# A change to a kernel

A Trainium2 kernel in raw Bass. Each change is traced through the code before it is run; then its result is given, and at the end why.

## The inputs

From the reference program:

~~~python
D_MODEL = 1024
BATCH = 1
SEQ = 512
DEPTH = 1
GRID_W = 64
WIN_H_MAX = 8
WIN_W = 16
ATTN_HEADS = 8
ATTN_HEAD_DIM = 64
ATTN_WIDTH = ATTN_HEADS * ATTN_HEAD_DIM
DN_HEADS = 4
DN_HEAD_DIM = 128
DN_WIDTH = DN_HEADS * DN_HEAD_DIM
DN_CONV = 5
DN_CHUNK = 64
D_MIX = ATTN_WIDTH + DN_WIDTH
IN_COLS = 3 * ATTN_WIDTH + 4 * DN_WIDTH + 4 * DN_HEADS
N_GROUPS = 8
EXPERTS_PER_GROUP = 8
N_EXPERTS = N_GROUPS * EXPERTS_PER_GROUP
TOP_K_IN_GROUP = 2
D_EXPERT = D_MODEL // 4
MOE_BLOCK = 256
EPS = 1e-6
ML_HEADS = 4
ML_HEAD_DIM = 256
ML_W = ML_HEADS * ML_HEAD_DIM
ML_CHUNK = 64
SC_W = D_MODEL
CONV_K = 3
SB_HEADS = 16
SB_HEAD_DIM = 64
SB_W = SB_HEADS * SB_HEAD_DIM
SB_BLOCK = 128
N_BRANCH = 3
D_FF = 4 * D_MODEL
SPLIT_SIZES = (ML_W, ML_W, ML_W, ML_W, ML_HEADS, ML_HEADS,
               SC_W, SC_W, SC_W,
               SB_W, SB_W, SB_W,
               D_MODEL, D_MODEL, D_MODEL)
N_IN = sum(SPLIT_SIZES)
_drawn_inputs = setup_inputs
def setup_inputs(seed=0):
    out = dict(first_inputs(seed))
    for name, value in second_inputs(seed + 1).items():
        if name != "x":
            out[name + "_2"] = value
    return out
def setup_inputs(seed=0):
    import zlib
    import numpy as np
    out = dict(_drawn_inputs(seed))
    spreads = {}
    factors = {'ln1_g': 2.751,
     'attn_q_norm_g': 3.846,
     'attn_k_norm_g': 4.367,
     'attn_out_norm_g': 11.996,
     'dn_out_norm_g': 5.118,
     'ln2_g': 3.954,
     'router_group_b': 6.877,
     'router_expert_b': 4.398,
     'ml_norm_g_2': 149.328,
     'norm_mlp_g_2': 10.296,
     'norm_final_g_2': 23.435,
     'conv_w_2': 2.881,
     'w_sc_proj_2': 2.892,
     'w_sb_proj_2': 4.328}
    for name, (base, spread) in spreads.items():
        noise = np.random.default_rng([zlib.crc32(name.encode()), seed]).standard_normal(out[name].shape)
        drawn = base * np.exp(spread * noise) if base else spread * noise
        out[name] = __import__('jax').numpy.asarray(drawn.astype(out[name].dtype))
    for name, factor in factors.items():
        out[name] = (out[name] * factor).astype(out[name].dtype)
    return out
~~~

## The kernel

This version passes the check below. Parts that the changes do not touch are left out, as marked.

~~~python
from contextlib import contextmanager
import numpy as np
import concourse.bass as bass
from concourse import mybir
F32 = mybir.dt.float32
F32R = mybir.dt.float32r
I32 = mybir.dt.int32
U32 = mybir.dt.uint32
ALU = mybir.AluOpType
ACT = mybir.ActivationFunctionType
X_AXIS = mybir.AxisListType.X
P = 128
T = 512
TT = T // P
D = 1024
# ... lines 16 to 29 left out
HS, DS = 16, 64
# ... lines 31 to 35 left out
BIG = 1e30
# ... lines 37 to 49 left out
CONSTS = ("ident", "le", "ge", "lt", "gt", "diag16", "ones")
# ... lines 51 to 55 left out
def build(nc, x_in, cols_in, rows_in, consts_in, bias_in, w_in, w_ab, w_out, w_router, w_gate, w_up, w_down,
# ... lines 57 to 60 left out
    for i in range(3 * BANK):
        h = nc.alloc_semaphore(f"local{i}")
# ... lines 63 to 66 left out
    def local(name):
        k = len(stages)
        i = used.get(k, 0)
        used[k] = i + 1
        num = banks[k % 3][i]
        if num in holders:
            nc.release_semaphore(holders[num])
        holders[num] = nc.alloc_semaphore(name, num=num)
        return holders[num]
# ... lines 76 to 82 left out
    o_a = o_x + TT * D * 4
# ... lines 84 to 86 left out
    o_w = o_p + 4608
    end = 229344
    KB = 1024
    def at(name, offset, shape, dt=F32):
        size = int(np.prod(shape[1:])) * 4
        assert offset % 32 == 0 and offset + size <= end, (name, offset, size, end)
        return nc.alloc_sbuf_tensor_at(name, shape, dt, offset=offset)
# ... lines 94 to 105 left out
    PS = nc.alloc_psum_tensor("PS", [P, 8, 512], F32)
    const = {n: consts[:, i, :] for i, n in enumerate(CONSTS)}
    ident, ones = const["ident"], const["ones"]
# ... lines 109 to 112 left out
    def middle(ap, n):
        return ap.rearrange("p (a f) -> p a f", a=1).broadcast_to([P, n, ap.shape[-1]])
# ... lines 115 to 120 left out
    passed = {n: sem(f"{n}_passed") for n in ("sp", "pe", "pool")}
# ... lines 122 to 127 left out
    class Steps:
# ... lines 129 to 134 left out
        def wait(self, n=None):
            self.eng.wait_ge(self.sem, self.n if n is None else n)
# ... lines 137 to 163 left out
    def split_hi(act, u, u_reg, uses, wide=False):
# ... lines 165 to 173 left out
        nc.scalar.activation(parts(u, wide)[0], raw[:, raw_slot(u), :], ACT.Copy).then_inc(hi_ready, 1)
    def split_lo(dve, u, u_reg, wide=False):
# ... lines 176 to 178 left out
        hi, lo = parts(u, wide)
        nc.vector.tensor_tensor(lo, raw[:, raw_slot(u), :], hi.bitcast(F32),
                                ALU.subtract).then_inc(lo_ready, 1)
# ... lines 182 to 256 left out
        add_stage(sp=sp_part, pe=pe_part, act=act_part, dve=dve_part, **({"pool": pool_part} if pool_part else {}))
    def slabs(w, c0, n):
        return [w[:, c0 + UC * j:c0 + UC * (j + 1)] for j in range(n)]
    def transposes(tag, src_tile, gain, n_c=KT, dst_hi=act_hi, dst_lo=act_lo, dst_f32=None, bank=0):
# ... lines 261 to 267 left out
        def act_part(act, st):
            for c in range(n_c):
# ... lines 270 to 272 left out
                nc.scalar.activation(dst, PS[:, bank + c % 8, :], ACT.Copy, scale=g).then_inc(s_h, 1)
# ... lines 274 to 328 left out
        for tt in range(TT):
# ... lines 330 to 346 left out
    add_stage(sp=first_sp, act=first_act, dve=first_dve, pe=lambda pe: pe.wait_ge(s_load, 7 * 16), pool=first_pool)
# ... lines 348 to 369 left out
    def attention():
# ... lines 371 to 380 left out
        s_pt, s_pts, s_av, s_o = local("a_pt"), local("a_pts"), local("a_av"), local("a_o")
        N = HA * TT
        def pe_part(pe):
# ... lines 384 to 397 left out
            def values(u):
# ... lines 399 to 405 left out
                last.then_inc(s_av, 1)
# ... lines 407 to 419 left out
        def act_part(act, st):
            def copy(u):
                act.wait_ge(s_pt, u + 1)
                if u >= DEEP:
                    act.wait_ge(s_av, u - DEEP + 1)
                nc.scalar.activation(probT[:, u % DEEP, :, :].rearrange("p a b -> p (a b)"), PS[:, 4 + u % 2, :], ACT.Copy).then_inc(s_pts, 1)
            def exponentials(u):
                act.wait_ge(s_max, u + 1)
                if u >= DEEP:
                    act.wait_ge(s_pt, u - DEEP + 1)
                nc.scalar.activation(prob[:, u % DEEP, :], logit[:, u % DEEP, :], ACT.Exp, bias=nmx[:, u:u + 1],
                                     accum_out=rsum[:, u:u + 1]).then_inc(s_exp, 1)
# ... lines 432 to 439 left out
        def dve_part(dve, st):
            def head_out(h):
                dve.wait_ge(s_exp, TT * (h + 1))
                st.then(nc.vector.reciprocal(rinv[:, TT * h:TT * (h + 1)], rsum[:, TT * h:TT * (h + 1)]))
                dve.wait_ge(s_av, TT * (h + 1))
# ... lines 445 to 449 left out
            for u in range(N):
# ... lines 451 to 455 left out
                st.then(nc.vector.tensor_tensor_reduce(
                    out=logit[:, u % DEEP, :], in0=PS[:, u % DEEP, :],
                    in1=attn_bias[:, h, k0:k0 + GH, :].rearrange("p r c -> p (r c)"),
                    scale=1.0, scalar=-3e38, op0=ALU.add, op1=ALU.max, accum_out=mx[:, u:u + 1]))
# ... lines 460 to 481 left out
    ab = at("ab", o_s, [P, TT, 16])
    def small_product(tag, w_f32, w_hi, w_lo, w_rows, n, dst):
        landed = (small_uses.index(tag) + 1) * 16
        s_wh, s_wl, s_p, s_r = local(f"{tag}_wh"), local(f"{tag}_wl"), local(f"{tag}_p"), local(f"{tag}_r")
        def act_part(act, st):
            act.wait_ge(s_small, landed)
            nc.scalar.activation(w_hi[:, :, :], w_f32[:, :, :], ACT.Copy).then_inc(s_wh, 1)
        def dve_part(dve, st):
            dve.wait_ge(s_wh, 1)
            nc.vector.tensor_tensor(w_lo[:, :, :], w_f32[:, :, :], w_hi[:, :, :].bitcast(F32), ALU.subtract).then_inc(s_wl, 1)
# ... lines 492 to 525 left out
    def conv_stage():
        s_pads, s_c, s_g0, s_g1 = local("pads"), local("cv_c"), local("cv_g0"), local("cv_g1")
# ... lines 528 to 530 left out
        def convolve(dve, st, j):
# ... lines 532 to 534 left out
            for w in range(1, CONV):
                for i in tiles:
# ... lines 537 to 541 left out
                    else:
                        last.then_inc(s_c, 1)
# ... lines 544 to 555 left out
        def act_also(act, st, j, left):
            if j == 0:
                act.wait_ge(s_g0, 1)
                nc.scalar.activation(rates[:, :], row("a_log", 8), ACT.Exp).then_inc(s_g1, 1)
                nc.scalar.activation(t_c[:, :, :], t_b[:, :, :], ACT.Exp, scale=-1.0).then_inc(s_g1, 1)
                act.wait_ge(s_g1, 2)
                nc.scalar.activation(t_c[:, :, :], t_c[:, :, :], ACT.Ln, bias=1.0).then_inc(s_g1, 1)
                nc.scalar.activation(beta[:, :, :], ab[:, :, 8:16], ACT.Sigmoid).then_inc(s_g1, 1)
            elif j >= 2:
                for i in (2 * (j - 2), 2 * (j - 2) + 1):
                    act.wait_ge(s_c, i + 1)
# ... lines 567 to 573 left out
    def to_tokens():
        s_t, s_c = local("dt_t"), local("dt_c")
        def pe_part(pe):
            for kind in range(3):
                for tt in range(TT):
                    u = kind * TT + tt
                    if u >= 8:
                        pe.wait_ge(s_c, u - 7)
# ... lines 582 to 584 left out
        def act_part(act, st):
            for u in range(3 * TT):
                act.wait_ge(s_t, u + 1)
                dst = (dq_tok, dk_tok, dv_tok)[u // TT]
                nc.scalar.activation(dst[:, u % TT, :], PS[:, u % 8, :], ACT.Copy).then_inc(s_c, 1)
# ... lines 590 to 606 left out
    def grams():
# ... lines 608 to 620 left out
                last = nc.tensor.matmul(PS[:, 6, tt * 8 + 4:tt * 8 + 8], const["ge"], g[:, tt, 4:8], start=True, stop=True)
            last.then_inc(s_g, 1)
        def act_part(act, st):
            for b in range(8):
                act.wait_ge(s_g, b + 1)
                dst = (KK, KQ)[b // 4]
                nc.scalar.activation(dst[:, b % 4, :], PS[:, b % 6, :], ACT.Copy).then_inc(s_gc, 1)
# ... lines 628 to 652 left out
    def delta_batch(d, pair):
# ... lines 654 to 680 left out
        def pe_part(pe):
            for hb in range(2):
                pe.wait_ge(s_tg, hb + 1)
                nc.tensor.matmul(PS[:, 6 + hb, :], ones, flat(vT, hb), start=True, stop=True).then_inc(s_gr, 1)
# ... lines 685 to 721 left out
        def take(eng, st, who, s, hb):
            products, takers, banks = STEPS[s]
            eng.wait_ge(s_mm, 2 * s + hb + 1)
            for (by, dst, how), b in zip(takers, banks):
# ... lines 726 to 729 left out
                if by == "act":
                    nc.scalar.activation(out, ps, ACT.Copy).then_inc(s_ea, 1)
# ... lines 732 to 735 left out
                else:
                    nc.vector.scalar_tensor_tensor(dst[:, hb, :, :], ps.rearrange("p (a b) -> p a b", b=P), -1.0,
                                                   middle(ident, TT), ALU.mult, ALU.add).then_inc(s_ev, 1)
# ... lines 739 to 753 left out
        def act_part(act, st):
            for hb in range(2):
                act.wait_ge(s_raw, hb + 1)
                nc.scalar.activation(flat(dec, hb), flat(dec, hb), ACT.Exp, scale=-1.0).then_inc(s_exp, 1)
            for hb in range(2):
                act.wait_ge(s_raw, 3 + hb)
                nc.scalar.activation(flat(qkT, hb), flat(qkT, hb), ACT.Exp).then_inc(s_exp, 1)
                nc.scalar.activation(flat(qeT, hb), PS[:, 6 + hb, :], ACT.Exp).then_inc(s_exp, 1)
            act.wait_ge(s_raw, 6)
            nc.scalar.activation(eglast[:, dh[0]:dh[1] + 1, :], glast[:, dh[0]:dh[1] + 1, :], ACT.Exp).then_inc(s_exp, 1)
            nc.scalar.activation(kdsc[:, dh[0]:dh[1] + 1, :], kdsc[:, dh[0]:dh[1] + 1, :], ACT.Exp).then_inc(s_exp, 1)
# ... lines 765 to 768 left out
        def dve_part(dve, st):
            nc_v = nc.vector
            for hb in range(2):
                nc_v.tensor_tensor(vT[:, hb, :, :], middle(const[incl], TT), bc(g[:, :, dh[hb]]), ALU.mult).then_inc(s_tg, 1)
# ... lines 773 to 784 left out
            for hb in range(2):
# ... lines 786 to 793 left out
                nc_v.tensor_tensor(flat(lo_m, hb), flat(lo_m, hb), flat(pw, hb), ALU.subtract).then_inc(s_prep, 1)
            for hb in range(2):
                nc_v.tensor_tensor(kdsc[:, dh[hb], :], glast[:, dh[hb], :], gc[:, :, dh[hb]], ALU.subtract).then_inc(s_raw, 1)
# ... lines 797 to 801 left out
            for n, tt in enumerate(order):
                for hb in range(2):
                    if n:
                        dve.wait_ge(s_pv, 2 * (n - 1) + hb + 1)
                        nc_v.tensor_tensor(vnew[:, hb, :], u_m[:, hb, tt, :], PS[:, 3 * hb, 0:P], ALU.subtract).then_inc(s_vn, 1)
# ... lines 807 to 822 left out
    def beta_exp():
        s_e = local("be_e")
        def act_part(act, st):
            nc.scalar.activation(t_a[:, :, :], gc[:, :, :], ACT.Exp).then_inc(s_e, 1)
        def dve_part(dve, st):
            dve.wait_ge(s_e, 1)
# ... lines 829 to 838 left out
    def gate_z():
        s_z = local("gz")
        def act_part(act, st):
            nc.scalar.activation(dn_z[:, :, :], z_tok[:, :, :], ACT.Silu).then_inc(s_z, 1)
        def dve_part(dve, st):
            dve.wait_ge(s_z, 1)
# ... lines 845 to 849 left out
    def split_into(tag, src, hi, lo):
        s_h = local(f"{tag}_h")
        def act_part(act, st):
            for c in range(0, KT, 2):
                nc.scalar.activation(hi[:, c:c + 2, :], src[:, c:c + 2, :], ACT.Copy).then_inc(s_h, 1)
# ... lines 855 to 882 left out
    both = at("both", o_b + 13 * KB, [P, TT, NE])
# ... lines 884 to 896 left out
    def route():
        s_i, s_e0, s_e1, s_c, s_p = local("rt_i"), local("rt_e0"), local("rt_e1"), local("rt_c"), local("rt_p")
# ... lines 899 to 907 left out
        def act_part(act, st):
            act.wait_ge(s_e0, 1)
            nc.scalar.activation(eg, tmp8, ACT.Exp).then_inc(s_e1, 1)
            act.wait_ge(s_e0, 2)
            nc.scalar.activation(e21, den, ACT.Exp).then_inc(s_e1, 1)
        def dve_part(dve, st):
# ... lines 914 to 924 left out
            V.tensor_tensor(tmp8, G, bc8(gmax), ALU.subtract).then_inc(s_e0, 1)
# ... lines 926 to 935 left out
            V.tensor_tensor(den, v2, v1, ALU.subtract).then_inc(s_e0, 1)
# ... lines 937 to 946 left out
            V.tensor_tensor(both[:, :, :], onehot[:, 0, :, :], onehot[:, 1, :, :], ALU.add).then_inc(s_c, 1)
# ... lines 948 to 977 left out
        def pe_part(pe):
            pe.wait_ge(s_c, 1)
            for tt in range(TT):
# ... lines 981 to 983 left out
                nc.tensor.matmul(o, const["lt"], both[:, tt, :], start=(tt == 0), stop=True)
            for tt in range(TT):
                last = nc.tensor.matmul(PS[:, 6, 0:NE], ones, both[:, tt, :], start=(tt == 0), stop=(tt == TT - 1))
# ... lines 987 to 989 left out
    tok_hi = at("tok_hi", o_a, [P, TT, D], F32R)
    tok_lo = at("tok_lo", o_a + 16 * KB, [P, TT, D], F32R)
# ... lines 992 to 994 left out
    def select():
        s_h, s_first = local("sl_h"), local("sl_first")
        def act_part(act, st):
            for tt in range(TT):
                nc.scalar.activation(tok_hi[:, tt, :], xn2[:, tt, :], ACT.Copy).then_inc(s_h, 1)
        def dve_part(dve, st):
            for tt in range(TT):
                dve.wait_ge(s_h, tt + 1)
                nc.vector.tensor_tensor(tok_lo[:, tt, :], xn2[:, tt, :], tok_hi[:, tt, :].bitcast(F32), ALU.subtract)
# ... lines 1004 to 1014 left out
    def sort_tokens():
        s_b, s_e = local("so_b"), local("so_e")
        def pool_part(pool, st):
            nc.gpsimd.memset(sorted_h[:, :, SLOTS:SLOTS + blk], 0.0)
        def pe_part(pe):
            for u in range(2 * KT):
                c, half = divmod(u, 2)
                if u >= 8:
                    pe.wait_ge(s_e, u - 7)
                for tt in range(TT):
                    for k, src in enumerate((tok_hi, tok_lo)):
# ... lines 1026 to 1028 left out
        def act_part(act, st):
            for u in range(2 * KT):
                c, half = divmod(u, 2)
                act.wait_ge(s_b, u + 1)
                nc.scalar.activation(sorted_h[:, c, half * 512:(half + 1) * 512], PS[:, u % 8, :], ACT.Copy,
                                     scale=col("ln2_i", c)).then_inc(s_e, 1)
        add_stage(pool=pool_part, pe=pe_part, act=act_part)
    sort_tokens()
    st_hi = at("st_hi", o_a, [P, 2, KT, P], F32R)
    st_lo = at("st_lo", o_a + 8 * KB, [P, 2, KT, P], F32R)
    y_sb = at("y_sb", o_a + 16 * KB, [P, 4, D])
# ... lines 1040 to 1047 left out
    def experts():
# ... lines 1049 to 1051 left out
        s_z, s_stat, s_silu, s_hid, s_tr, s_hh, s_hl = (local("ex_" + n) for n in ("z", "stat", "silu", "hid", "tr", "hh", "hl"))
        s_ya, s_yd = sem("ex_ya"), sem("ex_yd")
        s_cp = local("ex_cp")
# ... lines 1055 to 1080 left out
        last = At(NE // BODY, 0)
        def sp_part(sp):
            def store(e, slot, before, filled):
# ... lines 1084 to 1086 left out
                if filled is not None:
# ... lines 1088 to 1091 left out
            def body(a):
                for k, w in enumerate((w_gate, w_up)):
# ... lines 1094 to 1112 left out
        def pool_part(pool, st):
            nc.gpsimd.memset(st_hi[:, :, :, blk:P].bitcast(F32), 0.0)
            nc.gpsimd.memset(st_lo[:, :, :, blk:P].bitcast(F32), 0.0).then_inc(s_z, 1)
            def body(a):
# ... lines 1117 to 1124 left out
                nc.gpsimd.tensor_tensor(st_lo[:, b, :, 0:blk], src, st_hi[:, b, :, 0:blk].bitcast(F32), ALU.subtract).then_inc(s_stat, 1)
            each(pool, body)
        def turn(pe, e, b, had_one):
# ... lines 1128 to 1130 left out
            for j in range(2):
                i = nc.tensor.transpose(PS[:, 2, j * P:(j + 1) * P], hid[:, b, j * P:(j + 1) * P], ident)
            i.then_inc(s_tr, 1)
        def down(pe, e, b, s, u, had_two):
# ... lines 1135 to 1140 left out
            for half in range(2):
                c = slice(half * 512, (half + 1) * 512)
                for j in range(2):
                    for k, (x_, w_) in enumerate(((hT_hi, h), (hT_hi, l), (hT_lo, h))):
# ... lines 1145 to 1147 left out
        def pe_part(pe):
            pe.wait_ge(s_z, 1)
            def product(a, k):
# ... lines 1151 to 1154 left out
                for c in range(KT):
                    for m, (x_, w_) in enumerate(((st_hi, h), (st_hi, l), (st_lo, h))):
# ... lines 1157 to 1174 left out
        def act_hid(act, a):
# ... lines 1176 to 1179 left out
            nc.scalar.activation(hT_hi[:, b, :, :].rearrange("p j n -> p (j n)"), PS[:, 2, 0:DE], ACT.Copy).then_inc(s_hh, 1)
        def y_out(eng, a, half, s_y):
# ... lines 1182 to 1185 left out
            c = slice(half * 512, (half + 1) * 512)
            src, dst = PS[0:blk, 3 + 2 * b + half, :], y_sb[0:blk, slot, c]
            (nc.scalar.activation(dst, src, ACT.Copy) if half == 0 else nc.vector.tensor_copy(dst, src)).then_inc(s_y, 1)
# ... lines 1189 to 1206 left out
        def dve_hid(dve, a):
            b = (a.p - 1) % 2
            dve.wait_ge(s_hh, a.e)
            nc.vector.tensor_tensor(hT_lo[:, b, :, :].rearrange("p j n -> p (j n)"), PS[:, 2, 0:DE],
                                    hT_hi[:, b, :, :].rearrange("p j n -> p (j n)").bitcast(F32), ALU.subtract).then_inc(s_hl, 1)
# ... lines 1212 to 1230 left out
        add_stage(sp=sp_part, pool=pool_part, pe=pe_part, act=act_part, dve=dve_part)
    experts()
    ov_w = at("ov_w", o_w + 8 * KB, [P, 3, UNIT])
    ov_st = at("ov_st", o_a, [P, KT, blk])
# ... lines 1235 to 1237 left out
    ov_y = at("ov_y", o_a + 16 * KB, [P, D])
    def extra_blocks():
        s_w, s_st, s_gu, s_si, s_hi2, s_tr, s_ht, s_dn, s_y, s_yo = (
# ... lines 1241 to 1248 left out
        def sp_part(sp):
# ... lines 1250 to 1253 left out
            def body(k):
# ... lines 1255 to 1257 left out
                for i, w in enumerate((w_gate, w_up)):
# ... lines 1259 to 1261 left out
                sp.wait_ge(s_y, k + 1)
# ... lines 1263 to 1275 left out
        def pe_part(pe):
            def body(k):
# ... lines 1278 to 1286 left out
                for j in range(2):
                    last = nc.tensor.transpose(PS[:, 2, j * blk:(j + 1) * blk], ov_h[0:blk, j * P:(j + 1) * P], ident[0:blk, 0:blk])
# ... lines 1289 to 1298 left out
        def act_part(act, st):
            def body(k):
# ... lines 1301 to 1303 left out
                nc.scalar.activation(ov_hT[:, :, 0:blk], PS[:, 2, 0:2 * blk].rearrange("p (j n) -> p j n", j=2), ACT.Copy).then_inc(s_ht, 1)
            each(act, body)
        def dve_part(dve, st):
            def body(k):
# ... lines 1308 to 1311 left out
                nc.vector.tensor_copy(ov_y[0:blk, :].rearrange("p (a b) -> p a b", a=2), PS[0:blk, 3:5, :]).then_inc(s_y, 1)
            each(dve, body)
        stage_no = len(stages)
        add_stage(sp=sp_part, pool=pool_part, pe=pe_part, act=act_part, dve=dve_part)
# ... lines 1316 to 1336 left out
        add_stage(sp=sp_part, pool=pool_part, dve=dve_part)
# ... lines 1338 to 1373 left out
    def ml_out(eng, st, j, ps):
        k, j = divmod(j, 4)
        if k < 2:
            return nc.scalar.activation((mq, mk)[k][:, 2 * j:2 * j + 2, :], ps, ACT.Copy)
        if k == 2:
            return nc.scalar.activation(v_aug[:, :, j, 0:DM], ps, ACT.Copy)
        return nc.scalar.activation(so[:, :, j * DM:(j + 1) * DM], ps, ACT.Sigmoid)
    dense("ml", slabs(w_in2, C_Q, 16), ["feature"] * 8 + ["token"] * 8, ml_out, "act", loaded=RAW)
    ri = at("ri", o_a, [P, T])
    rlf = at("rlf", o_a + 2 * KB, [P, T])
    rz = at("rz", o_a + 4 * KB, [P, T])
    rcum = at("rcum", o_a + 6 * KB, [P, T])
    rR = at("rR", o_a + 8 * KB, [P, T])
    rm = at("rm", o_a + 10 * KB, [P, T])
    sel4 = at("sel4", o_a + 12 * KB, [P, HM, P])
    def ml_rows():
        s_a, s_e, s_l, s_t, s_r, s_b, s_f = (local("mr_" + n) for n in ("a", "e", "l", "t", "r", "b", "f"))
        def pool_part(pool, st):
            nc.gpsimd.memset(v_aug[:, :, :, DM:VA], 1.0)
        def dve_part(dve, st):
            V = nc.vector
            st.then(V.tensor_tensor(gt[:, :, :], gt[:, :, :], middle(row("b_if", 8), TT), ALU.add))
            V.scalar_tensor_tensor(lt[:, :, :], gt[:, :, HM:2 * HM], -1.0, gt[:, :, HM:2 * HM], ALU.mult, ALU.max).then_inc(s_a, 1)
            st(V.memset(rz[0:HM, :], 0.0))
            st(V.tensor_copy(sel4[0:HM, :, :], ident[0:HM, 0:HM].rearrange("p (h m) -> p h m", m=1).broadcast_to([HM, HM, P])))
            dve.wait_ge(s_e, 2)
            V.scalar_tensor_tensor(lf[:, :, :], gt[:, :, HM:2 * HM], 0.0, lt[:, :, :], ALU.min, ALU.subtract).then_inc(s_l, 1)
# ... lines 1401 to 1404 left out
            st.then(V.tensor_tensor(ri[0:HM, :], ri[0:HM, :], rcum[0:HM, :], ALU.subtract))
# ... lines 1406 to 1414 left out
            V.tensor_tensor(wst[:, :, :], ucol[:, :, :], rlast[:, :, :], ALU.subtract).then_inc(s_r, 1)
        def act_part(act, st):
            act.wait_ge(s_a, 1)
            nc.scalar.activation(lt[:, :, :], lt[:, :, :], ACT.Exp, scale=-1.0).then_inc(s_e, 1)
            act.wait_ge(s_e, 1)
            nc.scalar.activation(lt[:, :, :], lt[:, :, :], ACT.Ln, bias=1.0).then_inc(s_e, 1)
            act.wait_ge(s_b, 2)
            for h in range(HM):
                nc.scalar.activation(Rb[:, h, :], PS[:, 2 + h, :], ACT.Copy).then_inc(s_f, 1)
            act.wait_ge(s_r, 2)
            nc.scalar.activation(wst[:, :, :], wst[:, :, :], ACT.Exp)
            nc.scalar.activation(emcol[:, :, :], emcol[:, :, :], ACT.Exp, scale=-1.0)
        def pe_part(pe):
            pe.wait_ge(s_l, 1)
            for b, src in enumerate((gt, lf)):
                for tt in range(TT):
                    last = nc.tensor.transpose(PS[0:HM, b, tt * P:(tt + 1) * P], src[:, tt, 0:HM], ident)
            last.then_inc(s_t, 1)
            pe.wait_ge(s_r, 1)
            for b, src in enumerate((ri, rm)):
                for tt in range(TT):
                    last = nc.tensor.transpose(PS[:, 6, b * 16 + tt * HM:b * 16 + (tt + 1) * HM], src[0:HM, tt * P:(tt + 1) * P], ident[0:HM, 0:HM])
# ... lines 1437 to 1442 left out
    def ml_keys():
        s_t, s_c = local("mk_t"), local("mk_c")
        def pe_part(pe):
            for u in range(TT * HM):
                tt, h = divmod(u, HM)
                if u >= 7:
                    pe.wait_ge(s_c, u - 6)
                for k in range(2):
                    last = nc.tensor.transpose(PS[:, u % 7, k * P:(k + 1) * P], mk[:, 2 * h + k, tt * P:(tt + 1) * P], ident)
                last.then_inc(s_t, 1)
        def act_part(act, st):
            for u in range(TT * HM):
                tt, h = divmod(u, HM)
                act.wait_ge(s_t, u + 1)
                nc.scalar.activation(kw[:, tt, h * DM:(h + 1) * DM], PS[:, u % 7, 0:DM], ACT.Copy, scale=wst[:, tt, h:h + 1]).then_inc(s_c, 1)
        add_stage(pe=pe_part, act=act_part)
    ml_keys()
    y_tok = at("y_tok", o_a, [P, TT, D])
    cst = at("cst", o_a + 16 * KB, [P, 2, 2, VA])
    sT = at("sT", o_a + 24 * KB, [P, 2, TT, P])
    abc = at("abc", o_a + 28 * KB, [P, 2, TT - 1, P])
    SC = DM ** -0.5
    def ml_pair(pair):
        tag = f"m{pair}_"
        s_sc, s_wi, s_ex, s_sT, s_q, s_num, s_cu, s_cs, s_y = (local(tag + n) for n in ("sc", "wi", "ex", "sT", "q", "num", "cu", "cs", "y"))
        heads = (2 * pair, 2 * pair + 1)
        def pe_part(pe):
            for hb, h in enumerate(heads):
                for i in range(TT):
                    s = slice(i * P, (i + 1) * P)
# ... lines 1473 to 1475 left out
            for c in range(TT):
                for hb, h in enumerate(heads):
                    pe.wait_ge(s_sT, hb + 1)
                    if c:
                        pe.wait_ge(s_q, hb + 1)
                        pe.wait_ge(s_cs, 2 * (c - 1) + hb + 1)
                        pe.wait_ge(s_y, 2 * (c - 1) + hb + 1)
# ... lines 1483 to 1488 left out
                if c < TT - 1:
                    for hb, h in enumerate(heads):
# ... lines 1491 to 1494 left out
        def act_part(act, st):
            for hb, h in enumerate(heads):
                for c in range(1, TT):
                    i = nc.scalar.activation(abc[:, hb, c - 1, :], Rb[:, h, c * P:(c + 1) * P], ACT.Exp, scale=-1.0, bias=rlast[:, c - 1, h:h + 1])
                i.then_inc(s_ex, 1)
                act.wait_ge(s_wi, hb + 1)
                nc.scalar.activation(flat(sT, hb), flat(sT, hb), ACT.Exp, scale=-1.0).then_inc(s_ex, 1)
        def dve_part(dve, st):
            V = nc.vector
            for hb, h in enumerate(heads):
                for i in range(TT):
                    last = V.tensor_scalar(sT[:, hb, i, :], Rb[:, h, i * P:(i + 1) * P], ucol[:, i, h:h + 1], 0.0, ALU.subtract, ALU.max)
                last.then_inc(s_wi, 1)
            for hb, h in enumerate(heads):
                dve.wait_ge(s_ex, 2 * hb + 2)
                st.then(V.tensor_tensor(sT[:, hb, :, :], sT[:, hb, :, :], middle(const["le"], TT), ALU.mult))
# ... lines 1511 to 1513 left out
                V.scalar_tensor_tensor(mq[:, 2 * h:2 * h + 2, P:T], mq[:, 2 * h:2 * h + 2, P:T], SC, middle(a, 2),
                                       ALU.mult, ALU.mult).then_inc(s_q, 1)
            for c in range(TT):
                if c < TT - 1:
                    for hb, h in enumerate(heads):
# ... lines 1519 to 1528 left out
                for hb, h in enumerate(heads):
# ... lines 1530 to 1534 left out
                    s = slice(h * DM, (h + 1) * DM)
                    V.scalar_tensor_tensor(y_tok[:, c, s], PS[:, 2 + hb, 0:DM], d, so[:, c, s], ALU.mult, ALU.mult).then_inc(s_y, 1)
# ... lines 1537 to 1552 left out
    def merge_with(sig, first, split=False):
        def out_fn(dve, st, j, ps):
            s = slice(2 * j, 2 * j + 2)
# ... lines 1556 to 1563 left out
            return nc.vector.tensor_tensor(act_lo[:, s, :], merged[:, s, :], act_hi[:, s, :].bitcast(F32), ALU.subtract)
# ... lines 1565 to 1568 left out
    bqT = at("bqT", o_w, [P, KT, T])
    bkT = at("bkT", o_w + 16 * KB, [P, KT, T])
    bv_tok = at("bv_tok", o_b, [P, TT, D])
    sig_b = at("sig_b", o_b + 16 * KB, [P, KT, T])
    def branches():
        s_pad = local("br_pad")
        parts_of = []
        def part(w, c0, n, mode, by, fn, hi=act_hi, lo=act_lo):
            parts_of.extend((src, mode, by, hi, lo, fn, j) for j, src in enumerate(slabs(w, c0, n)))
        def two(j):
            return slice(2 * j, 2 * j + 2)
        def scb_out(dve, st, j, ps):
            V = nc.vector
            tiles = (2 * j, 2 * j + 1)
            if j == 0:
                dve.wait_ge(s_pad, 1)
            for c in tiles:
                st(V.tensor_scalar(sc_c[:, c, :], sc_z[:, c, 0:T], col("conv2", 3 * c), None, ALU.mult))
            for w in (1, 2):
                for c in tiles:
                    st.wait(st.n - 1)
                    st(V.scalar_tensor_tensor(sc_c[:, c, :], sc_z[:, c, w:w + T], col("conv2", 3 * c + w), sc_c[:, c, :], ALU.mult, ALU.add))
            st.wait()
            st.then(V.tensor_tensor(sc_c[:, two(j), :], sc_c[:, two(j), :], ps, ALU.mult))
            st.then(V.tensor_copy(y_hi[:, two(j), :], sc_c[:, two(j), :]))
            return V.tensor_tensor(y_lo[:, two(j), :], sc_c[:, two(j), :], y_hi[:, two(j), :].bitcast(F32), ALU.subtract)
        def copy_to(dst, scale=1.0):
            return lambda eng, st, j, ps: nc.scalar.activation(dst[:, two(j), :], ps, ACT.Copy, scale=scale)
        part(w_in2, C_GML, 4, "feature", "act", sigmoid_to(sig_w))
        part(w_ml, 0, 4, "feature", "dve", merge_with(sig_w, True), y_hi, y_lo)
        part(w_in2, C_SCC, 4, "feature", "act", copy_to(sc_c))
        part(w_in2, C_SCU, 4, "feature", "dve",
             lambda eng, st, j, ps: nc.vector.tensor_tensor(sc_z[:, two(j), 2:2 + T], sc_c[:, two(j), :], ps, ALU.mult))
        part(w_in2, C_SCB, 4, "feature", "dve", scb_out)
        part(w_in2, C_GSC, 4, "feature", "act", sigmoid_to(sig_sc))
        part(w_sc, 0, 4, "feature", "dve", merge_with(sig_sc, False), y_hi, y_lo)
        part(w_in2, C_SBQ, 4, "feature", "act", copy_to(bqT, DS ** -0.5))
        part(w_in2, C_SBK, 4, "feature", "act", copy_to(bkT))
        part(w_in2, C_SBV, 4, "token", "act",
             lambda eng, st, j, ps: nc.scalar.activation(bv_tok[:, :, j * UC:(j + 1) * UC], ps, ACT.Copy))
        part(w_in2, C_GSB, 4, "feature", "act", sigmoid_to(sig_b))
        sources, modes, bys, his, los, fns, js = (list(v) for v in zip(*parts_of))
        dense("branches", sources, modes, lambda eng, st, j, ps: fns[j](eng, st, js[j], ps), bys, his, los,
              pool_part=lambda pool, st: nc.gpsimd.memset(sc_z[:, :, 0:2], 0.0).then_inc(s_pad, 1))
# ... lines 1613 to 1658 stand in the diff
                if h >= 2:
# ... lines 1660 to 1666 stand in the diff
            scores(1)
            for h in range(HS):
                sums(h)
                if h:
                    values(h - 1)
                if h + 2 < HS:
# ... lines 1673 to 1738 stand in the diff
    b_lo = at("b_lo", o_w + 16 * KB, [P, KT, T], F32R)
    transposes("tby", lambda tt, c: by_tok[:, tt, c * P:(c + 1) * P], None, dst_hi=b_hi, dst_lo=b_lo)
    dense("psb", slabs(w_sb, 0, 4), "feature", merge_with(sig_b, False, split=True), "dve", b_hi, b_lo)
    dense("wout2", slabs(w_out2, 0, 4), "token", residual_out, "dve")
    hidden("h3", "mlp2")
    def mlp():
        u0 = Stream.n
        NCH = DFF // D
        Stream.n += 8 * NCH
        s_relu, s_sq, s_bh, s_bl, s_add = (local("mlp_" + n) for n in ("relu", "sq", "bh", "bl", "add"))
        rl = at("rl", o_w, [P, 2, 2, T])
        sq = at("sq", o_w + 8 * KB, [P, 2, 2, T])
        def each(eng, body):
            body(0)
            with eng.Fori(1, NCH - 1) as c:
                body(c)
            body(NCH - 1)
        def num(c, j):
            s = u0 + j
            if isinstance(c, int):
                s += 8 * c
                return s, s, s // RAW + 1
            return s, c * 8 + s, c * 2 + s // RAW + 1
        def sp_part(sp):
            def body(c):
                for j in range(8):
                    s, u, _ = num(c, j)
                    if j < 4:
                        src = w_up2[:, bass.ds(c * D + j * UC, UC)].rearrange("(c p) n -> p c n", p=P)
                    else:
                        src = w_down2[bass.ds(c * D, D), (j - 4) * UC:(j - 3) * UC].rearrange("(c p) n -> p c n", p=P)
                    load_unit(sp, s, u, ("p (c n) -> p c n", dict(c=KT)), src)
            each(sp, body)
        def pe_part(pe):
            def body(c):
                for j in range(8):
                    s, u, _ = num(c, j)
# ... lines 1776 to 1786 left out
                    for m in range(2 if j < 4 else TT):
                        f = slice(m * P, m * P + P)
                        for k in range(KT):
# ... lines 1790 to 1795 left out
                            for n, (a_, b_) in enumerate(three):
# ... lines 1797 to 1819 left out
        def dve_part(dve, st):
            def body(c):
                for j in range(8):
# ... lines 1823 to 1826 left out
                    else:
                        dve.wait_ge(pe_unit, u + 1)
                        f = slice((j - 4) * UC, (j - 3) * UC)
# ... lines 1830 to 1833 left out
                    if j < 4:
                        dve.wait_ge(s_sq, c * 4 + (j + 1))
                        dve.wait_ge(s_bh, c * 4 + (j + 1))
                        nc.vector.tensor_tensor(y_lo[:, 2 * j:2 * j + 2, :], sq[:, j % 2, :, :], y_hi[:, 2 * j:2 * j + 2, :].bitcast(F32),
                                                ALU.subtract).then_inc(s_bl, 1)
                    split_lo(dve, *ahead(c, j)[:2])
            each(dve, body)
        add_stage(sp=sp_part, pe=pe_part, act=act_part, dve=dve_part)
# ... lines 1842 to 1851 left out
        for tt in range(TT):
            nc.vector.tensor_tensor(xn3[:, tt, :], xn3[:, tt, :], gfin[:, :], ALU.mult).then_inc(s_fin, 1)
    def final_sp(sp):
        for tt in range(TT):
# ... lines 1856 to 1859 left out
    return_stages = stages if upto is None else stages[:upto]
# ... lines 1861 to 1865 left out
    with nc.Block() as block:
# ... lines 1867 to 1872 left out
        def _(pe):
            for k, stage in enumerate(return_stages):
# ... lines 1875 to 1878 left out
        def _(act):
            st = Steps(act, "act")
            for k, stage in enumerate(return_stages):
# ... lines 1882 to 1885 left out
        def _(dve):
            st = Steps(dve, "dve")
            for k, stage in enumerate(return_stages):
# ... lines 1889 to 1892 left out
        def _(pool):
            st = Steps(pool, "pool")
            for k, stage in enumerate(return_stages):
# ... lines 1896 to 1902 left out
def lay_out(a):
# ... lines 1904 to 1906 left out
    def by_rows(w):
        return w.reshape(KT, P, -1).transpose(1, 0, 2).copy()
# ... lines 1909 to 1929 left out
    first = np.clip(qc - WIN // 2, 0, GW - WIN)
# ... lines 1931 to 1934 left out
    bias = np.where(inside[:, None, None, :], table, f(-BIG)).astype(f)
    w_in, w_in2 = np.asarray(a["w_in"][0]), np.asarray(a["w_in_2"][0])
    g0 = 4 * D
    return {
        "x": np.asarray(a["x"]), "cols": c, "rows": np.broadcast_to(r, (P, NROWS)).copy(), "consts": constant_matrices(),
        "bias": bias, "w_in": w_in, "w_ab": by_rows(w_in[:, -16:]), "w_out": np.asarray(a["w_out"][0]),
# ... lines 1941 to 1945 left out
        "gfin": np.broadcast_to(np.asarray(a["norm_final_g_2"]), (P, D)).copy(),
    }
def kernel(**inputs):
# ... lines 1949 to 1953 left out
    args.append(nc.dram_tensor("out_y", (1, T, D), F32, kind="ExternalOutput").ap())
    build(nc, *args)
    r = run_bass_kernel_spmd(nc, [{f"in_{n}": np.ascontiguousarray(v) for n, v in arrays.items()}], core_ids=[0])
    return np.asarray(r.results[0]["out_y"])
~~~

## The check

Each version is built for the chip and then run in the instruction-level simulator with its race detector on. The run must end, and the outputs must be finite and agree with the reference within bounds. A version can fail by a data race, a semaphore race, a deadlock, NaN or inf, wrong values, a read of memory that it has not written, or a refusal by the build. The simulator fills memory that was never written with NaN and refuses most reads of bytes that still belong to an earlier tile. The race detector takes semaphore waits and drains, with what follows from them, as order. Queue order serves between TensorE's matmuls and transposes, except in the row-tile case below; on another engine it does not order a compute instruction's write after an earlier compute instruction's read, whatever the distance. It also counts as data races, when nothing orders them, two engines on one PSUM bank and 32-partition quadrant, reads included; two matmuls from different row tiles of one tiling mode into one bank and quadrant; and two Pool instructions in which different Q7 cores both read or both write the same 16 partitions, the cores being counted from each operand's start partition. A wait on an engine's compute instruction covers its earlier compute instructions. Most reads of SBUF or PSUM bytes last written under another tensor's name are refused, padding included.

## Change 1, to the kernel above

~~~diff
--- before.py
+++ after.py
@@ -1613,46 +1613,50 @@
     branches()
     by_tok = at("by_tok", o_a, [P, TT, D])
     NZ = 1280
-    zs = at("zs", o_a + 16 * KB, [P, 3, NZ])
-    zl = at("zl", o_w + 32 * KB, [P, 2, NZ])
-    OFF = {0: 512, 1: 1024, 2: 896}
-    def later(j):
-        return slice(OFF[j], OFF[j] + T - (j + 1) * P)
+    sb_l = [at(f"sb_l{i}", o_a + 16 * KB + 4 * NZ * i, [P, NZ]) for i in range(3)]
+    sb_lo = [at(f"sb_lo{i}", o_a + 16 * KB + 4 * NZ * i, [P, NZ], F32R) for i in range(3)]
+    sb_hi = [at(f"sb_hi{i}", o_w + 32 * KB + 4 * NZ * i, [P, NZ], F32R) for i in range(2)]
+    sb_id = at("sb_id", o_a + 31 * KB, [P, P], F32R)
+    sb_mask = at("sb_mask", o_a + 31 * KB + 512, [P, P], F32R)
+    sb_tri = at("sb_tri", o_w + 42 * KB, [P, P], F32R)
+    sb_one = at("sb_one", o_w + 42 * KB + 512, [P, P], F32R)
+    OFF = {0: 0, 1: 512, 2: 1024, 3: 896}
+    def from_block(i, j):
+        return slice(OFF[i] + (j - i) * P, OFF[i] + T - i * P)
     def block_of(j, tt):
-        a = j * P if tt == j else OFF[j] + (tt - j - 1) * P
+        a = OFF[j] + (tt - j) * P
         return slice(a, a + P)
+    PARTS = (slice(0, 512), slice(512, NZ))
     def stick():
-        s_z, s_zc, s_zd, s_ab, s_e, s_ln, s_sp, s_suf, s_arg, s_A, s_av, s_y = (
-            local("sb_" + n) for n in ("z", "zc", "zd", "ab", "e", "ln", "sp", "suf", "arg", "A", "av", "y"))
-        zps = PS[:, 0:3, :].rearrange("p b n -> p (b n)")
-        sps = PS[:, 3:6, :].rearrange("p b n -> p (b n)")
-        def z_of(h):
-            return zs[:, h % 3, :]
-        def l_of(h):
-            return zl[:, h % 2, :]
+        s_c, s_z, s_mn, s_e, s_ln, s_sp, s_hi, s_lo, s_suf, s_A, s_av, s_y = (
+            local("sb_" + n) for n in ("c", "z", "mn", "e", "ln", "sp", "hi", "lo", "suf", "A", "av", "y"))
+        def psum(h):
+            return PS[:, 3 * (h % 2):3 * (h % 2) + 3, :].rearrange("p b n -> p (b n)")
         def pe_part(pe):
             def scores(h):
-                if h:
-                    pe.wait_ge(s_zc, h)
-                    pe.wait_ge(s_zd, h)
+                if h >= 2:
+                    pe.wait_ge(s_A, h - 1)
                 r = slice((h % 2) * DS, (h % 2) * DS + DS)
+                z = psum(h)
                 for j in range(TT):
-                    k = bkT[r, h // 2, j * P:(j + 1) * P]
-                    last = nc.tensor.matmul(zps[:, block_of(j, j)], k, bqT[r, h // 2, j * P:(j + 1) * P], start=True, stop=True)
-                    if j < TT - 1:
-                        last = nc.tensor.matmul(zps[:, later(j)], k, bqT[r, h // 2, (j + 1) * P:T], start=True, stop=True)
+                    nc.tensor.matmul(z[:, from_block(j, j)], bkT[r, h // 2, j * P:(j + 1) * P], bqT[r, h // 2, j * P:T],
+                                     start=(j < 3), stop=False, skip_group_check=True)
+                if h == 0:
+                    pe.wait_ge(s_c, 4)
+                for j in range(TT):
+                    last = nc.tensor.matmul(z[:, block_of(j, j)], sb_id[:, :], sb_mask[:, :], start=False, stop=(j == TT - 1),
+                                            skip_group_check=True)
                 last.then_inc(s_z, 1)
             def sums(h):
-                pe.wait_ge(s_sp, h + 1)
-                if h:
-                    pe.wait_ge(s_arg, h)
+                z = psum(h)
                 for i in range(TT):
                     for j in range(i, TT):
-                        tri = const["ge"] if j == i else ones
-                        last = nc.tensor.matmul(sps[:, block_of(i, j)], tri, l_of(h)[:, block_of(j, j)], start=(j == i), stop=(j in (i, TT - 1)))
-                        if j < TT - 1:
-                            a = block_of(i, j + 1).start
-                            last = nc.tensor.matmul(sps[:, a:a + T - (j + 1) * P], tri, l_of(h)[:, later(j)], start=(j == i), stop=False)
+                        tri = sb_tri if j == i else sb_one
+                        if i == 0 and j < 2:
+                            pe.wait_ge(s_lo, 2 * h + j + 1)
+                        for part in (sb_hi[h % 2], sb_lo[h % 3]):
+                            last = nc.tensor.matmul(z[:, from_block(i, j)], tri[:, :], part[:, from_block(j, j)],
+                                                    start=False, stop=(i == TT - 1 and part is sb_lo[h % 3]), skip_group_check=True)
                 last.then_inc(s_suf, 1)
             def values(h):
                 pe.wait_ge(s_A, h + 1)
@@ -1660,7 +1664,7 @@
                     pe.wait_ge(s_y, h - 1)
                 for tt in range(TT):
                     for j in range(tt + 1):
-                        last = nc.tensor.matmul(PS[:, 6 + h % 2, tt * DS:(tt + 1) * DS], z_of(h)[:, block_of(j, tt)],
+                        last = nc.tensor.matmul(PS[:, 6 + h % 2, tt * DS:(tt + 1) * DS], sb_l[h % 3][:, block_of(j, tt)],
                                                 bv_tok[:, j, h * DS:(h + 1) * DS], start=(j == 0), stop=(j == tt))
                 last.then_inc(s_av, 1)
             scores(0)
@@ -1673,66 +1677,55 @@
                     scores(h + 2)
             values(HS - 1)
         def act_part(act, st):
-            def copy(h):
+            def exponentials(h):
                 act.wait_ge(s_z, h + 1)
                 if h >= 3:
                     act.wait_ge(s_av, h - 2)
-                nc.scalar.activation(z_of(h)[:, T:NZ], zps[:, T:NZ], ACT.Copy).then_inc(s_zc, 1)
+                for c in PARTS:
+                    nc.scalar.activation(sb_l[h % 3][:, c], psum(h)[:, c], ACT.Abs).then_inc(s_mn, 1)
+                for k, c in enumerate(PARTS):
+                    act.wait_ge(s_mn, 2 * h + k + 1)
+                    nc.scalar.activation(sb_l[h % 3][:, c], sb_l[h % 3][:, c], ACT.Exp, scale=-1.0).then_inc(s_e, 1)
             def logs(h):
-                act.wait_ge(s_ab, h + 1)
-                nc.scalar.activation(l_of(h), l_of(h), ACT.Exp, scale=-1.0).then_inc(s_e, 1)
-                act.wait_ge(s_e, h + 1)
-                nc.scalar.activation(l_of(h), l_of(h), ACT.Ln, bias=1.0).then_inc(s_ln, 1)
+                for k, c in enumerate(PARTS):
+                    act.wait_ge(s_e, 2 * h + k + 1)
+                    nc.scalar.activation(sb_l[h % 3][:, c], sb_l[h % 3][:, c], ACT.Ln, bias=1.0).then_inc(s_ln, 1)
             def weights(h):
-                act.wait_ge(s_arg, h + 1)
-                nc.scalar.activation(z_of(h), z_of(h), ACT.Exp).then_inc(s_A, 1)
+                act.wait_ge(s_suf, h + 1)
+                nc.scalar.activation(sb_l[h % 3][:, :], psum(h)[:, 0:NZ], ACT.Exp).then_inc(s_A, 1)
             def out_y(h):
                 act.wait_ge(s_av, h + 1)
                 nc.scalar.activation(by_tok[:, :, h * DS:(h + 1) * DS], PS[:, 6 + h % 2, 0:TT * DS].rearrange("p (t e) -> p t e", e=DS),
                                      ACT.Copy).then_inc(s_y, 1)
             nc.scalar.preload_act_table_set("natural_log_exp_and_others")
-            copy(0)
+            nc.scalar.activation(sb_id[:, :], ident, ACT.Copy).then_inc(s_c, 1)
+            nc.scalar.activation(sb_mask[:, :], const["ge"], ACT.Copy, scale=-1e5).then_inc(s_c, 1)
+            nc.scalar.activation(sb_tri[:, :], const["ge"], ACT.Copy, scale=-1.0).then_inc(s_c, 1)
+            nc.scalar.activation(sb_one[:, :], ones, ACT.Copy, scale=-1.0).then_inc(s_c, 1)
+            exponentials(0)
             logs(0)
             for h in range(HS):
                 if h + 1 < HS:
-                    copy(h + 1)
-                if h:
-                    weights(h - 1)
+                    exponentials(h + 1)
+                weights(h)
                 if h + 1 < HS:
                     logs(h + 1)
-                if h >= 2:
-                    out_y(h - 2)
-            weights(HS - 1)
-            out_y(HS - 2)
+                if h:
+                    out_y(h - 1)
             out_y(HS - 1)
         def dve_part(dve, st):
             V = nc.vector
-            def mask_and_abs(h):
-                dve.wait_ge(s_z, h + 1)
-                if h >= 3:
-                    dve.wait_ge(s_av, h - 2)
-                V.scalar_tensor_tensor(z_of(h)[:, 0:T].rearrange("p (a b) -> p a b", b=P), middle(const["ge"], TT), -1e5,
-                                       zps[:, 0:T].rearrange("p (a b) -> p a b", b=P), ALU.mult, ALU.add).then_inc(s_zd, 1)
-                dve.wait_ge(s_zc, h + 1)
-                dve.wait_ge(s_zd, h + 1)
+            for h in range(HS):
+                z, l, lo, hi = psum(h), sb_l[h % 3], sb_lo[h % 3], sb_hi[h % 2]
                 if h >= 2:
                     dve.wait_ge(s_suf, h - 1)
-                V.scalar_tensor_tensor(l_of(h), z_of(h), -1.0, z_of(h), ALU.mult, ALU.max).then_inc(s_ab, 1)
-            def softplus(h):
-                dve.wait_ge(s_ln, h + 1)
-                V.scalar_tensor_tensor(l_of(h), z_of(h), 0.0, l_of(h), ALU.max, ALU.add).then_inc(s_sp, 1)
-            def arg(h):
-                dve.wait_ge(s_suf, h + 1)
-                V.tensor_tensor(z_of(h), z_of(h), sps[:, 0:NZ], ALU.subtract).then_inc(s_arg, 1)
-            mask_and_abs(0)
-            softplus(0)
-            for h in range(HS):
-                if h:
-                    arg(h - 1)
-                if h + 1 < HS:
-                    mask_and_abs(h + 1)
-                    softplus(h + 1)
-            arg(HS - 1)
+                for k, c in enumerate(PARTS):
+                    dve.wait_ge(s_ln, 2 * h + k + 1)
+                    V.scalar_tensor_tensor(l[:, c], z[:, c], 0.0, l[:, c], ALU.max, ALU.add).then_inc(s_sp, 1)
+                    dve.wait_ge(s_sp, 2 * h + k + 1)
+                    V.tensor_copy(hi[:, c], l[:, c]).then_inc(s_hi, 1)
+                    dve.wait_ge(s_hi, 2 * h + k + 1)
+                    V.tensor_tensor(lo[:, c], l[:, c], hi[:, c].bitcast(F32), ALU.subtract).then_inc(s_lo, 1)
         add_stage(pe=pe_part, act=act_part, dve=dve_part)
     stick()
     b_hi = at("b_hi", o_w, [P, KT, T], F32R)
~~~

### Trace

1. Hunks in order.
 - Buffers: `zs`/`zl` go. New are `sb_l0..2` (F32) and `sb_lo0..2` (F32R) at the same offsets `o_a + 16 KB + 5120 i`, `sb_hi0..1` at `o_w + 32 KB`, and four 512-byte F32R constants at `o_a + 31 KB` and `o_w + 42 KB`.
 - Layout: `OFF`, `from_block`, `block_of` and `PARTS` change.
 - Semaphores: the `local` names change to c, z, mn, e, ln, sp, hi, lo, suf, A, av, y.
 - PSUM: head h uses banks 0-2 (even) or 3-5 (odd) for both scores and sums.
 - PE: the mask is added by matmul, and the sums accumulate onto the scores as F32R hi and lo.
 - `values` reads `sb_l`.
 - ACT: Abs/Exp, Ln, Exp from PSUM. DVE: softplus and hi/lo split.

2. Layout by hand. `from_block(0,0)`=0:512, `(1,1)`=512:896, `(3,3)`=896:1024, `(2,2)`=1024:1280. They tile 0:1280 without gap or overlap. Banks: block 0 fills bank 0, blocks 1 and 3 share bank 1, block 2 is in bank 2. No matmul output crosses a bank. `from_block(0,1)`=128:512 has width 384, equal to `from_block(1,1)`. `from_block(1,3)`=768:896 has width 128, equal to `(3,3)`. `block_of(1,3)`=768:896 is used by `values`, inside block 1.

3. Space. `sb_l2` ends at o_a+16384+15360 = o_a+31744 = o_a+31 KB. The id and mask end at o_a+32 KB, the extent that `tok_lo` also reaches. `sb_hi` ends at o_w+42 KB and the constants at o_w+43 KB. The old `zl` ended at 42 KB. The value of `o_w` and what else lives past o_w+42 KB are left out, so the last KB cannot be checked. All offsets added are multiples of 32.

4. Does the start flag on two groups in bank 1 destroy data? `start=(j < 3)`: j=1 clears bank 1's bits and writes 512:896. j=3 has start False and finds clear bits at 896:1024, so it overwrites. The Trainium skill's PSUM page gives exactly this idiom: flag only the first matmul in the bank, with disjoint columns. The masks then add on set bits, and `sums` adds on set bits. Stop has no hardware effect per that page, and each new matmul carries `skip_group_check=True`. Per that page, hardware allows reading between matmuls of an open group when synchronised. Correct on this count.

5. Row tiles. Scores use K=64 at partition 0 (even h) or 64 (odd h). Heads 0 and 1 now have different banks, and heads 0 and 2 share both tile and bank. Old code shared banks across parity behind waits; here that case is absent. The mask matmul is K=128, a different tiling mode from the K=64 one, so the "one tiling mode" collision rule does not match. For odd heads, whether queue order covers a tile at row 64 followed by the full array remains a small doubt. The stated conflict needs two row tiles of one mode.

6. F32R operands. `sb_id`, `sb_mask`, `sb_tri`, `sb_one` are written by ACT under F32R names, and `sb_hi`, `sb_lo` by DVE under F32R names. Both operands of every such matmul are F32R. `scores(0)` waits `s_c` 4, after all four copies. ACT issues those before its first `s_z` wait, so no cycle. Later heads are ordered by the same PE queue wait.

7. Aliased names: is `sb_l` read after `sb_lo` wrote it? For h=0: Abs, Exp, Ln and softplus all write `sb_l0`. `tensor_copy` reads `l`; `tensor_tensor` reads `l[:, c]` and writes `lo[:, c]` element for element in place. PE reads only `sb_lo0`. Then `weights(0)` rewrites all 1280 columns as `sb_l0` before `values(0)` reads. Part 1 is still named `sb_l` when its own pass reads it. Every read matches its last writer.

8. DVE order. The copy waits `s_sp` 2h+k+1 and the subtract waits `s_hi` 2h+k+1, which also covers the earlier reads of `l`. Reuse of `sb_hi0` at h=2: `wait_ge(s_suf, 1)`, after sums(0) and, through `s_lo`, after DVE's own subtract. The softplus has one PSUM input and one SBUF input, which is legal.

9. Can PE write a bank that DVE still reads? sums(h) starts after `s_lo` 2h+1, with DVE possibly reading banks 1-2 for part 1. The i=0, j=0 pair writes 0:512 only, bank 0. Before j=1 it waits 2h+2. By i=1, which writes bank 1, both parts are finished. For part 0, DVE reads bank 0 while ACT's Abs of part 1 may read banks 1-2: disjoint. While sums(h) writes one triple, Abs(h+1) reads the other. `values` and `out_y` stay in 6 and 7.

10. ACT order. Exp waits `s_mn` 2h+k+1 and Ln waits `s_e` 2h+k+1; both run in place after completion. `weights(h)` waits `s_suf` h+1: PE's reads of `sb_lo` are over and, by chain, DVE's writes. scores(2) waits `s_A` 1 = weights(0) has read banks 0-2; scores(15) waits 14 = weights(13). Abs(3) rewrites `sb_l0` after `s_av` 1, so values(0) has read it. Abs is in every table set per the ScalarE page, so the preloaded set serves.

11. Deadlock, first trips. PE: scores 0, 1, sums 0 (needs `s_lo` 1, 2 from logs(0)), scores 2 (needs `s_A` 1). ACT: exponentials 0, logs 0, exponentials 1 (`s_z` 2 given), weights 0 (`s_suf` 1), logs 1. Then iteration 1: exponentials 2 (`s_z` 3 given), weights 1 (`s_suf` 2, from logs 1), logs 2, out_y 0 (`s_av` 1, after sums 1). Middle, h=7: exponentials 8 needs `s_z` 9 from PE trip 6 and `s_av` 6 = values(5) in trip 6, both behind weights(6), already issued. values(6) in PE trip 7 needs `s_y` 5 = out_y(4) in ACT trip 5. Last: weights 15 after sums 15; out_y 14, values 15 (`s_y` 14 = out_y 13), out_y 15. It drains.

12. Semaphores. Each name has one incrementing engine: c, mn, e, ln, A, y on ACT; sp, hi, lo on DVE; z, suf, av on PE. Twelve local names replace twelve, so the `banks` index stays in range. The old first use of banks 3-5 came later in the stage, but other stages such as `to_tokens` write eight banks without opening waits; the stage boundary lines are left out.

13. Values. The mask gives z-1e5 on the same `ge` blocks; |z| → exp(-|z|) → ln(1+·), plus max(z,0), is softplus, zero where masked. `tri` and `one` are -1, so PSUM becomes z minus the suffix sum, formerly `arg`. Hi plus lo keeps precision, and -1e5 rounded to F32R still makes exp zero. No uninitialised column is read: all 1280 are written.

14. Weighing: no fault was found. The riskiest access is the in-place `lo` over `l` under a second name, closed by the `sb_l` rewrite in `weights(h)` behind `act.wait_ge(s_suf, h + 1)`. Residual doubts are the unseen bytes past o_w+42 KB and the mode change between row tile 64 and the full array. The forecast is a pass.

Verdict before the run: it passes the check (chance of passing: 82 in 100).

### Result

The version passed the check. It also gave the right result on a Trainium2 chip.

## Why change 1 passed

A near version was refused by the build:

~~~text
AssertionError: scalar_tensor_tensor: in0 and in1 cannot both be in PSUM; an instruction reads at most one non-scalar input from PSUM (copy one to SBUF first)
  line 1953, in kernel: build(nc, *args)
  line 1883, in build: @block.vector
  line 1888, in _: stage["dve"](dve, st)
  line 1727, in dve_part: V.scalar_tensor_tensor(l[:, c], z[:, c], -1.0, z[:, c], ALU.mult, ALU.min).then_inc(s_mn, 1)
~~~

From that version to this one (the hunks that bear on the fault; 2 others are left out):

~~~diff
--- before.py
+++ after.py
@@ -1679,17 +1679,16 @@
         def act_part(act, st):
             def exponentials(h):
+                act.wait_ge(s_z, h + 1)
+                if h >= 3:
+                    act.wait_ge(s_av, h - 2)
+                for c in PARTS:
+                    nc.scalar.activation(sb_l[h % 3][:, c], psum(h)[:, c], ACT.Abs).then_inc(s_mn, 1)
                 for k, c in enumerate(PARTS):
                     act.wait_ge(s_mn, 2 * h + k + 1)
-                    nc.scalar.activation(sb_l[h % 3][:, c], sb_l[h % 3][:, c], ACT.Exp).then_inc(s_e, 1)
+                    nc.scalar.activation(sb_l[h % 3][:, c], sb_l[h % 3][:, c], ACT.Exp, scale=-1.0).then_inc(s_e, 1)
             def logs(h):
                 for k, c in enumerate(PARTS):
                     act.wait_ge(s_e, 2 * h + k + 1)
                     nc.scalar.activation(sb_l[h % 3][:, c], sb_l[h % 3][:, c], ACT.Ln, bias=1.0).then_inc(s_ln, 1)
-            def high(h):
-                if h >= 2:
-                    act.wait_ge(s_suf, h - 1)
-                for k, c in enumerate(PARTS):
-                    act.wait_ge(s_sp, 2 * h + k + 1)
-                    nc.scalar.activation(sb_hi[h % 2][:, c], sb_l[h % 3][:, c], ACT.Copy).then_inc(s_hi, 1)
             def weights(h):
                 act.wait_ge(s_suf, h + 1)
@@ -1721,13 +1718,11 @@
             for h in range(HS):
                 z, l, lo, hi = psum(h), sb_l[h % 3], sb_lo[h % 3], sb_hi[h % 2]
-                dve.wait_ge(s_z, h + 1)
-                if h >= 3:
-                    dve.wait_ge(s_av, h - 2)
-                for c in PARTS:
-                    V.scalar_tensor_tensor(l[:, c], z[:, c], -1.0, z[:, c], ALU.mult, ALU.min).then_inc(s_mn, 1)
+                if h >= 2:
+                    dve.wait_ge(s_suf, h - 1)
                 for k, c in enumerate(PARTS):
                     dve.wait_ge(s_ln, 2 * h + k + 1)
                     V.scalar_tensor_tensor(l[:, c], z[:, c], 0.0, l[:, c], ALU.max, ALU.add).then_inc(s_sp, 1)
-                for k, c in enumerate(PARTS):
+                    dve.wait_ge(s_sp, 2 * h + k + 1)
+                    V.tensor_copy(hi[:, c], l[:, c]).then_inc(s_hi, 1)
                     dve.wait_ge(s_hi, 2 * h + k + 1)
                     V.tensor_tensor(lo[:, c], l[:, c], hi[:, c].bitcast(F32), ALU.subtract).then_inc(s_lo, 1)
~~~

The place most easily broken is PSUM, which now holds scores, mask and suffix sums and feeds the elementwise work directly. Each VectorE instruction may take only one tensor input from it. The near version formed -|z| with `V.scalar_tensor_tensor(l[:, c], z[:, c], -1.0, z[:, c], ALU.mult, ALU.min)`, where both inputs are `psum(h)`. The build refused it, and its message states the rule; the PSUM page agrees, saying the second such input reads as zeros on the chip. Here `nc.scalar.activation(sb_l[h % 3][:, c], psum(h)[:, c], ACT.Abs)` has one PSUM input, and `scale=-1.0` on the Exp restores the sign. The remaining DVE read, `z[:, c], 0.0, l[:, c]`, pairs PSUM with SBUF.

Accumulation holds because `start=(j < 3)` leaves block 3 to find bits cleared by block 1's matmul in bank 1, while mask and sums use `start=False`. Bank order holds through `pe.wait_ge(s_lo, 2 * h + j + 1)`: all i=0 products write bank 0, and both DVE parts are done before bank 1 is written. The in-place `sb_lo` bytes are rewritten as `sb_l` by `weights(h)` behind `act.wait_ge(s_suf, h + 1)`, before `values(h)` reads them.

The trace in hindsight. The forecast was right. Step 8 decided it on the point where the near version fell: softplus "has one PSUM input and one SBUF input". Steps 4, 7, 9 and 10 close accumulation, naming, banks and slot reuse.

Step 9 is false in "DVE reads bank 0 while ACT's Abs of part 1 may read banks 1-2": DVE first waits for `s_ln` 2h+1, from a Ln that ACT issues after both Abs of head h, and that wait covers its earlier instructions, so Abs of part 1 has finished. The conclusion stands.

Step 11 is false in "both behind weights(6)": only scores(8) waits for weights(6), through `s_A` 7. values(5) waits for `s_A` 6, which is weights(5), and comes before scores(8) in PE's trip 6. Both are issued before exponentials(8), so the absence of deadlock stands.

Steps 3, 5 and 12 rested partly on left-out lines or an unstated rule. The pass settles the bytes up to o_w + 43 KB, the change from row tile 64 to the full array, and the stage-boundary order, as far as the check sees; the chip's result was also right.

To carry over. When a change makes elementwise steps read scores straight from PSUM instead of an SBUF copy, count the PSUM tensor inputs of each VectorE instruction, including one tensor used twice. Then follow the `start` flags through every bank that the accumulation now shares.
